# Reordering Vector-engine work around the attention output inside the mixer slots, and narrowing the Tensor engine's wait before the next head's projections

A Trainium2 kernel in raw Bass, reviewed for correctness before it was run.

## The reference

~~~python
import math
import jax
import jax.numpy as jnp
from jax import lax
import numpy as np
D_MODEL = 1024
BATCH = 1
SEQ = 512
DEPTH = 2
GRID_W = 64
CTX_LEN = 256
EPS = 1e-6
SSD_HEADS = 6
SSD_HEAD_DIM = 64
SSD_INNER = SSD_HEADS * SSD_HEAD_DIM
SSD_GROUPS = 2
SSD_STATE = 128
SSD_CONV = 4
SSD_CHUNK = 128
XBC_DIM = SSD_INNER + 2 * SSD_GROUPS * SSD_STATE
MLA_HEADS = 6
Q_LORA = 256
KV_LORA = 256
QK_NOPE = 64
QK_ROPE = 32
V_HEAD = 64
QK_DIM = QK_NOPE + QK_ROPE
MLA_OUT = MLA_HEADS * V_HEAD
ROPE_THETA = 10000.0
ROPE_PAIRS = QK_ROPE // 4
Q_BLOCK = 128
POOL_WINDOWS = (2, 4, 8, 16)
POOL_GROUPS = len(POOL_WINDOWS)
POOL_GROUP_DIM = 64
POOL_DIM = POOL_GROUPS * POOL_GROUP_DIM
MIX_DIM = SSD_INNER + MLA_OUT + POOL_DIM
D_FF = 4 * D_MODEL
OFF_Z = 0
OFF_XBC = OFF_Z + SSD_INNER
OFF_DT = OFF_XBC + XBC_DIM
OFF_QA = OFF_DT + 2 * SSD_HEADS
OFF_KVA = OFF_QA + Q_LORA
OFF_KROPE = OFF_KVA + KV_LORA
OFF_POOL = OFF_KROPE + QK_ROPE
IN_COLS = OFF_POOL + POOL_DIM
kernel_name = "hybrid_ssd_mla_pool_diffusion_block"
def rmsnorm(u, w):
    uf = u.astype(jnp.float32)
    y = uf * lax.rsqrt(jnp.mean(uf * uf, axis=-1, keepdims=True) + EPS)
    return (y * w.astype(jnp.float32)).astype(u.dtype)
def adaln(cond, mod_w, mod_b):
    m = jax.nn.silu(cond) @ mod_w + mod_b
    return jnp.split(m[..., None, :], 6, axis=-1)
def modulate(h, shift, scale):
    return h * (1.0 + scale) + shift
def squared_relu_mlp(h, w1, w2):
    return jnp.square(jax.nn.relu(h @ w1)) @ w2
def axial_rope_tables(n):
    rows = n // GRID_W
    row = jnp.repeat(jnp.arange(rows, dtype=jnp.float32), GRID_W)
    col = jnp.tile(jnp.arange(GRID_W, dtype=jnp.float32), rows)
    inv_freq = ROPE_THETA ** (-jnp.arange(ROPE_PAIRS, dtype=jnp.float32) / ROPE_PAIRS)
    ang = jnp.stack([row[:, None] * inv_freq, col[:, None] * inv_freq], axis=1)
    return jnp.cos(ang), jnp.sin(ang)
def apply_axial_rope(u, cos, sin):
    shp = u.shape
    ur = u.astype(jnp.float32).reshape(shp[:-1] + (2, 2, ROPE_PAIRS))
    u1, u2 = ur[..., 0, :], ur[..., 1, :]
    bshape = (shp[1],) + (1,) * (u.ndim - 3) + (2, ROPE_PAIRS)
    cos = cos.reshape(bshape)
    sin = sin.reshape(bshape)
    out = jnp.stack([u1 * cos - u2 * sin, u2 * cos + u1 * sin], axis=-2)
    return out.reshape(shp).astype(u.dtype)
def depthwise_conv_centred(u, w, b):
    k = w.shape[0]
    out = lax.conv_general_dilated(u, w[:, None, :].astype(u.dtype), (1,), [((k - 1) // 2, k // 2)],
                                   dimension_numbers=('NWC', 'WIO', 'NWC'),
                                   feature_group_count=u.shape[-1])
    return out + b
def ssd_inputs(proj, conv_w, conv_b, dt_bias):
    bsz, n = proj.shape[:2]
    z = proj[..., OFF_Z:OFF_XBC]
    xbc = jax.nn.silu(depthwise_conv_centred(proj[..., OFF_XBC:OFF_DT], conv_w, conv_b))
    xs = xbc[..., :SSD_INNER].reshape(bsz, n, SSD_HEADS, SSD_HEAD_DIM)
    bm = xbc[..., SSD_INNER:SSD_INNER + SSD_GROUPS * SSD_STATE].reshape(bsz, n, SSD_GROUPS, SSD_STATE)
    cm = xbc[..., SSD_INNER + SSD_GROUPS * SSD_STATE:].reshape(bsz, n, SSD_GROUPS, SSD_STATE)
    dt_raw = proj[..., OFF_DT:OFF_QA].astype(jnp.float32).reshape(bsz, n, 2, SSD_HEADS)
    dt = jax.nn.softplus(dt_raw + dt_bias.astype(jnp.float32))
    return z, xs, bm, cm, dt
def segsum_exp(a):
    l = a.shape[-1]
    cs = jnp.cumsum(a, axis=-1)
    diff = cs[..., :, None] - cs[..., None, :]
    mask = jnp.tril(jnp.ones((l, l), dtype=bool))
    return jnp.exp(jnp.where(mask, diff, -jnp.inf))
def ssd_chunked_scan(xs, dt, a, b_mat, c_mat, h0):
    f32 = jnp.float32
    bsz, n = xs.shape[:2]
    nc = n // SSD_CHUNK
    r = SSD_HEADS // SSD_GROUPS
    dt = dt.astype(f32)
    x = (xs.astype(f32) * dt[..., None]).reshape(bsz, nc, SSD_CHUNK, SSD_GROUPS, r, SSD_HEAD_DIM)
    adt = jnp.moveaxis((dt * a.astype(f32)).reshape(bsz, nc, SSD_CHUNK, SSD_GROUPS, r), 2, -1)
    bm = b_mat.astype(f32).reshape(bsz, nc, SSD_CHUNK, SSD_GROUPS, SSD_STATE)
    cm = c_mat.astype(f32).reshape(bsz, nc, SSD_CHUNK, SSD_GROUPS, SSD_STATE)
    a_cs = jnp.cumsum(adt, axis=-1)
    l_mat = segsum_exp(adt)
    cb = jnp.einsum('bclgn,bcsgn->bcgls', cm, bm)
    y_diag = jnp.einsum('bcgrls,bcsgrp->bclgrp', cb[:, :, :, None] * l_mat, x)
    decay_to_end = jnp.exp(a_cs[..., -1:] - a_cs)
    chunk_states = jnp.einsum('bclgn,bcgrl,bclgrp->bcgrpn', bm, decay_to_end, x)
    chunk_decay = jnp.exp(a_cs[..., -1])
    def carry_step(h, inp):
        s_c, d_c = inp
        return h * d_c[..., None, None] + s_c, h
    h_init = h0.astype(f32).reshape(bsz, SSD_GROUPS, r, SSD_HEAD_DIM, SSD_STATE)
    h_last, h_in = lax.scan(carry_step, h_init,
                            (jnp.moveaxis(chunk_states, 1, 0), jnp.moveaxis(chunk_decay, 1, 0)))
    h_in = jnp.moveaxis(h_in, 0, 1)
    y_off = jnp.einsum('bclgn,bcgrpn,bcgrl->bclgrp', cm, h_in, jnp.exp(a_cs))
    y = (y_diag + y_off).reshape(bsz, n, SSD_HEADS, SSD_HEAD_DIM)
    return y, h_last.reshape(bsz, SSD_HEADS, SSD_HEAD_DIM, SSD_STATE)
def ssd_bidirectional(xs, bm, cm, dt, a, h0_fwd, h0_bwd):
    flip = lambda t: jnp.flip(t, axis=1)
    y_f, h_f = ssd_chunked_scan(xs, dt[:, :, 0], a[0], bm, cm, h0_fwd)
    y_b, h_b = ssd_chunked_scan(flip(xs), flip(dt[:, :, 1]), a[1], flip(bm), flip(cm), h0_bwd)
    return y_f + flip(y_b), h_f, h_b
def ssd_output(y, xs, z, d_skip, norm_w):
    bsz, n = y.shape[:2]
    y = y + xs.astype(jnp.float32) * d_skip.astype(jnp.float32)[:, None]
    g = (y.reshape(bsz, n, SSD_INNER) * jax.nn.silu(z.astype(jnp.float32)))
    g = g.reshape(bsz, n, SSD_GROUPS, SSD_INNER // SSD_GROUPS)
    g = g * lax.rsqrt(jnp.mean(g * g, axis=-1, keepdims=True) + EPS)
    return (g.reshape(bsz, n, SSD_INNER) * norm_w.astype(jnp.float32)).astype(z.dtype)
def mla_qkv(proj, q_a_norm_w, w_q_b, kv_a_norm_w, w_kv_b, rope):
    bsz, n = proj.shape[:2]
    cq = rmsnorm(proj[..., OFF_QA:OFF_KVA], q_a_norm_w)
    q = (cq @ w_q_b).reshape(bsz, n, MLA_HEADS, QK_DIM)
    ckv = rmsnorm(proj[..., OFF_KVA:OFF_KROPE], kv_a_norm_w)
    k_rope = proj[..., OFF_KROPE:OFF_POOL]
    kv = (ckv @ w_kv_b).reshape(bsz, n, MLA_HEADS, QK_NOPE + V_HEAD)
    k_nope, v = kv[..., :QK_NOPE], kv[..., QK_NOPE:]
    q_nope, q_rope = q[..., :QK_NOPE], q[..., QK_NOPE:]
    if rope is not None:
        cos, sin = rope
        q_rope = apply_axial_rope(q_rope, cos, sin)
        k_rope = apply_axial_rope(k_rope, cos, sin)
    q = jnp.concatenate([q_nope, q_rope], axis=-1)
    k = jnp.concatenate([k_nope, jnp.broadcast_to(k_rope[:, :, None, :], (bsz, n, MLA_HEADS, QK_ROPE))], axis=-1)
    return q, k, v
def attend(q, k, v):
    s = jnp.einsum('bqhd,bkhd->bhqk', q, k, preferred_element_type=jnp.float32) * (QK_DIM ** -0.5)
    p = jax.nn.softmax(s, axis=-1).astype(v.dtype)
    return jnp.einsum('bhqk,bkhd->bqhd', p, v)
def attend_blocked(q, k, v):
    bsz, n, h, dq = q.shape
    qb = jnp.moveaxis(q.reshape(bsz, n // Q_BLOCK, Q_BLOCK, h, dq), 1, 0)
    out = lax.map(lambda qi: attend(qi, k, v), qb)
    return jnp.moveaxis(out, 0, 1).reshape(bsz, n, h, v.shape[-1])
def multiscale_pool(u, pool_w, pool_scale):
    bsz, n, _ = u.shape
    uf = u.astype(jnp.float32)
    cs = jnp.pad(jnp.cumsum(uf, axis=1), ((0, 0), (1, 0), (0, 0)))
    t = jnp.arange(n)
    outs = []
    for gi, w in enumerate(POOL_WINDOWS):
        sl = slice(gi * POOL_GROUP_DIM, (gi + 1) * POOL_GROUP_DIM)
        lo = jnp.clip(t - w // 2, 0, n)
        hi = jnp.clip(t + w - w // 2, 0, n)
        csg = cs[..., sl]
        mean = (jnp.take(csg, hi, axis=1) - jnp.take(csg, lo, axis=1)) / (hi - lo).astype(jnp.float32)[:, None]
        outs.append(mean - uf[..., sl])
    d = jnp.stack(outs, axis=2)
    y = jnp.einsum('blgc,gcd->blgd', d, pool_w.astype(jnp.float32)).reshape(bsz, n, POOL_DIM)
    return (y * pool_scale.astype(jnp.float32)).astype(u.dtype)
def hybrid_layer(x, ctx, c, c_ctx, rope, mod_w, mod_b, norm1_w, norm2_w, w_in, conv_w, conv_b,
                 dt_bias, a_log, ssd_d, ssd_norm_w, q_a_norm_w, w_q_b, kv_a_norm_w, w_kv_b,
                 pool_w, pool_scale, w_out, w_mlp1, w_mlp2, update_ctx):
    bsz, n, _ = x.shape
    m = ctx.shape[1]
    sh1, sc1, g1, sh2, sc2, g2 = adaln(c, mod_w, mod_b)
    csh1, csc1, cg1, csh2, csc2, cg2 = adaln(c_ctx, mod_w, mod_b)
    px = modulate(rmsnorm(x, norm1_w), sh1, sc1) @ w_in
    pc = modulate(rmsnorm(ctx, norm1_w), csh1, csc1) @ w_in
    a = -jnp.exp(a_log.astype(jnp.float32))
    zc, xsc, bmc, cmc, dtc = ssd_inputs(pc, conv_w, conv_b, dt_bias)
    zx, xsx, bmx, cmx, dtx = ssd_inputs(px, conv_w, conv_b, dt_bias)
    h_zero = jnp.zeros((bsz, SSD_HEADS, SSD_HEAD_DIM, SSD_STATE), jnp.float32)
    yc, hf_ctx, hb_ctx = ssd_bidirectional(xsc, bmc, cmc, dtc, a, h_zero, h_zero)
    yx, _, _ = ssd_bidirectional(xsx, bmx, cmx, dtx, a, hf_ctx, hb_ctx)
    ssd_x = ssd_output(yx, xsx, zx, ssd_d, ssd_norm_w)
    qc, kc, vc = mla_qkv(pc, q_a_norm_w, w_q_b, kv_a_norm_w, w_kv_b, None)
    qx, kx, vx = mla_qkv(px, q_a_norm_w, w_q_b, kv_a_norm_w, w_kv_b, rope)
    attn_x = attend_blocked(qx, jnp.concatenate([kx, kc], axis=1), jnp.concatenate([vx, vc], axis=1))
    pool_x = multiscale_pool(px[..., OFF_POOL:], pool_w, pool_scale)
    mix_x = jnp.concatenate([ssd_x, attn_x.reshape(bsz, n, MLA_OUT), pool_x], axis=-1) @ w_out
    x = x + g1 * mix_x
    x = x + g2 * squared_relu_mlp(modulate(rmsnorm(x, norm2_w), sh2, sc2), w_mlp1, w_mlp2)
    if update_ctx:
        ssd_c = ssd_output(yc, xsc, zc, ssd_d, ssd_norm_w)
        attn_c = attend(qc, kc, vc).reshape(bsz, m, MLA_OUT)
        pool_c = multiscale_pool(pc[..., OFF_POOL:], pool_w, pool_scale)
        mix_c = jnp.concatenate([ssd_c, attn_c, pool_c], axis=-1) @ w_out
        ctx = ctx + cg1 * mix_c
        ctx = ctx + cg2 * squared_relu_mlp(modulate(rmsnorm(ctx, norm2_w), csh2, csc2), w_mlp1, w_mlp2)
    return x, ctx
def setup_inputs(seed: int = 0) -> dict:
    key = jax.random.key(seed)
    ks = jax.random.split(key, 32)
    f32 = jnp.float32
    def nrm(k, shape, scale):
        return jax.random.normal(k, shape, f32) * scale
    def gain(k, shape):
        return 1.0 + 0.02 * jax.random.normal(k, shape, f32)
    dt0 = jnp.exp(jax.random.uniform(ks[11], (DEPTH, 2, SSD_HEADS), f32, math.log(1e-3), math.log(1e-1)))
    return {
        "x": nrm(ks[0], (BATCH, SEQ, D_MODEL), 1.0),
        "c": nrm(ks[1], (BATCH, D_MODEL), 1.0),
        "ctx": nrm(ks[2], (BATCH, CTX_LEN, D_MODEL), 1.0),
        "c_ctx": nrm(ks[3], (D_MODEL,), 1.0),
        "mod_w": nrm(ks[4], (DEPTH, D_MODEL, 6 * D_MODEL), 0.5 * D_MODEL ** -0.5),
        "mod_b": nrm(ks[5], (DEPTH, 6 * D_MODEL), 0.01),
        "norm1_w": gain(ks[6], (DEPTH, D_MODEL)),
        "norm2_w": gain(ks[7], (DEPTH, D_MODEL)),
        "w_in": nrm(ks[8], (DEPTH, D_MODEL, IN_COLS), D_MODEL ** -0.5),
        "conv_w": nrm(ks[9], (DEPTH, SSD_CONV, XBC_DIM), SSD_CONV ** -0.5),
        "conv_b": nrm(ks[10], (DEPTH, XBC_DIM), 0.01),
        "dt_bias": dt0 + jnp.log(-jnp.expm1(-dt0)),
        "a_log": jnp.log(jax.random.uniform(ks[12], (DEPTH, 2, SSD_HEADS), f32, 1.0, 16.0)),
        "ssd_d": 1.0 + 0.1 * jax.random.normal(ks[13], (DEPTH, SSD_HEADS), f32),
        "ssd_norm_w": gain(ks[14], (DEPTH, SSD_INNER)),
        "q_a_norm_w": gain(ks[15], (DEPTH, Q_LORA)),
        "w_q_b": nrm(ks[16], (DEPTH, Q_LORA, MLA_HEADS * QK_DIM), Q_LORA ** -0.5),
        "kv_a_norm_w": gain(ks[17], (DEPTH, KV_LORA)),
        "w_kv_b": nrm(ks[18], (DEPTH, KV_LORA, MLA_HEADS * (QK_NOPE + V_HEAD)), KV_LORA ** -0.5),
        "pool_w": nrm(ks[19], (DEPTH, POOL_GROUPS, POOL_GROUP_DIM, POOL_GROUP_DIM), POOL_GROUP_DIM ** -0.5),
        "pool_scale": gain(ks[20], (DEPTH, POOL_DIM)),
        "w_out": nrm(ks[21], (DEPTH, MIX_DIM, D_MODEL), MIX_DIM ** -0.5),
        "w_mlp1": nrm(ks[22], (DEPTH, D_MODEL, D_FF), D_MODEL ** -0.5),
        "w_mlp2": nrm(ks[23], (DEPTH, D_FF, D_MODEL), D_FF ** -0.5),
        "final_norm_w": gain(ks[24], (D_MODEL,)),
    }
def reference(x, c, ctx, c_ctx, mod_w, mod_b, norm1_w, norm2_w, w_in, conv_w, conv_b, dt_bias, a_log,
              ssd_d, ssd_norm_w, q_a_norm_w, w_q_b, kv_a_norm_w, w_kv_b, pool_w, pool_scale, w_out,
              w_mlp1, w_mlp2, final_norm_w):
    rope = axial_rope_tables(x.shape[1])
    for i in range(DEPTH):
        x, ctx = hybrid_layer(x, ctx, c, c_ctx, rope, mod_w[i], mod_b[i], norm1_w[i], norm2_w[i], w_in[i],
                              conv_w[i], conv_b[i], dt_bias[i], a_log[i], ssd_d[i], ssd_norm_w[i],
                              q_a_norm_w[i], w_q_b[i], kv_a_norm_w[i], w_kv_b[i], pool_w[i], pool_scale[i],
                              w_out[i], w_mlp1[i], w_mlp2[i], update_ctx=(i < DEPTH - 1))
    return rmsnorm(x, final_norm_w)
_drawn_inputs = setup_inputs
def setup_inputs(seed=0):
    import zlib
    import numpy as np
    out = dict(_drawn_inputs(seed))
    spreads = {}
    factors = {'ctx': 4.965,
     'norm1_w': 6.753,
     'norm2_w': 4.511,
     'conv_b': 64.0,
     'ssd_d': 64.0,
     'ssd_norm_w': 51.283,
     'q_a_norm_w': 8.0,
     'w_q_b': 2.685,
     'kv_a_norm_w': 8.0,
     'pool_scale': 8.0,
     'final_norm_w': 8.204}
    for name, (base, spread) in spreads.items():
        noise = np.random.default_rng([zlib.crc32(name.encode()), seed]).standard_normal(out[name].shape)
        drawn = base * np.exp(spread * noise) if base else spread * noise
        out[name] = jnp.asarray(drawn.astype(out[name].dtype))
    for name, factor in factors.items():
        out[name] = (out[name] * factor).astype(out[name].dtype)
    return out
~~~

## The kernel before

This version passed the check below.

Parts that the change does not touch are left out, as marked.

~~~python
from contextlib import ExitStack
import concourse.bass as bass
from concourse import mybir
F32 = mybir.dt.float32
F32R = mybir.dt.float32r
BF16 = mybir.dt.bfloat16
ALU = mybir.AluOpType
ACT = mybir.ActivationFunctionType
AX = mybir.AxisListType
P = 128
D_MODEL, SEQ, CTX_LEN, DEPTH = 1024, 512, 256, 2
T = SEQ + CTX_LEN
KB = D_MODEL // P
EPS = 1e-6
HEADS, HD, GROUPS, STATE = 6, 64, 2, 128
INNER = HEADS * HD
GH = HEADS // GROUPS
GW = GH * HD
QK_NOPE, QK_ROPE, V_HEAD = 64, 32, 64
QK_DIM = QK_NOPE + QK_ROPE
LORA = 256
D_FF = 4 * D_MODEL
NCH = T // P
XCH = SEQ // P
GAP = 8
XO = GAP
CO = GAP + SEQ + GAP
ROW = CO + CTX_LEN + GAP
SPAN = CO + CTX_LEN - XO
B_MISC, B_KVA, B_XS, B_B, B_C, B_QA, B_Z, B_POOL = 0, 1, 3, 6, 8, 10, 12, 15
NBLK = 17
CTX_BLOCKS = B_C
B_ATT = B_KVA
IN_PANELS, OUT_PANELS, FF_GROUPS = NBLK, KB, 4
LAYER_PANELS = IN_PANELS + OUT_PANELS + FF_GROUPS * 2 * KB
MOD_PANELS = 6 * KB
SH1, SC1, G1, SH2, SC2, G2 = range(6)
MOD_EARLY = KB
MOD_START = KB
MOD_IN = IN_PANELS + 1
MOD_OUT = 2 * (OUT_PANELS - 1)
MOD_PER_GROUP = MOD_PANELS // FF_GROUPS
FIRST_IN = MOD_START
FIRST_OUT = FIRST_IN + MOD_IN
FIRST_MLP = FIRST_OUT + MOD_OUT
PV = {}
# ... lines 47 to 51 left out
NPV = _at
CV = {}
# ... lines 54 to 58 left out
NCV = _at
# ... lines 60 to 63 left out
def build(nc, panels, mod_early, mod_late, x_in, cond_in, cond_rows, params, final_w, consts, masks, wqb_in, wkvb_in, poolw_in, out):
    ctx = ExitStack()
    with ctx:
# ... lines 67 to 125 left out
        DTN = NCH * 2 * HEADS
# ... lines 127 to 129 left out
        g = [ctx.enter_context(nc.psum_tensor(f"g{i}", [P, 1024], F32)) for i in range(2)]
        m01 = ctx.enter_context(nc.psum_tensor("m01", [P, 1024], F32))
        pair = ctx.enter_context(nc.psum_tensor("pair", [P, 1024], F32))
        pd, pmod = pair[:, 0:512], pair[:, 512:1024]
        def sem(name):
            return ctx.enter_context(nc.semaphore(name))
# ... lines 136 to 161 left out
        S = [{**both_layers, **{n: sem(f"{n}_{L}") for n in names}} for L in range(DEPTH)]
# ... lines 163 to 179 left out
        RUN_OUT, RUN_MLP = [1, 2 + FF_GROUPS], [2, 3 + FF_GROUPS]
        NORM_RUN = [0, RUN_OUT[0], RUN_MLP[0] + FF_GROUPS - 1, RUN_OUT[1], RUN_MLP[1] + FF_GROUPS - 1]
        NORMS = 2 * DEPTH + 1
        first_panel = [L * LAYER_PANELS for L in range(DEPTH)]
        LAST_PANEL = DEPTH * LAYER_PANELS - 1
        CODES = ((B_KVA, "kva_norm"), (B_QA, "qa_norm"))
        MIX = (B_Z, B_Z + 1, B_Z + 2, B_ATT, B_ATT + 1, B_ATT + 2, B_POOL, B_POOL + 1)
        MIX_ORDER = (0, 1, 2, 6, 7, 3, 4, 5)
# ... lines 188 to 195 left out
        BACK = (5, 4, 3, 2, 1)
        FORW = (4, 5, 0, 1, 2, 3)
# ... lines 198 to 214 left out
        def kchunks(c):
            return range(NCH) if c < XCH else range(XCH, NCH)
        def prepares(L, t):
            us = units(L)
            if t < len(us) and us[t][0] + 1 < HEADS and us[t][1] < 2:
                return us[t][0] + 1, us[t][1]
            return None, None
        DTI = {n: i for i, ns in enumerate((("v",), ("mag",), ("e",), ("den",), ("s",), ("s2", "csn"), ("poly", "w"), ("dt",),
# ... lines 223 to 298 left out
        def _(pool):
# ... lines 300 to 360 left out
            def ropes(L):
                s = S[L]
                R = slice(QK_NOPE, QK_DIM)
# ... lines 364 to 384 left out
        def _(act):
            A = nc.scalar.activation
# ... lines 387 to 391 left out
            def hi_part(n, i=0, stride=0):
# ... lines 393 to 395 left out
                A(w_hi[:, n % 2], w_raw[:, n % 2], ACT.Copy).then_inc(hi_ready, 1)
            def square(run, m, W, n=None, i=0, stride=0):
                if n is not None:
                    act.wait_ge(psum_free, 1 + n + 1 + stride * i)
# ... lines 400 to 451 left out
            def code_rstd(L, j):
# ... lines 453 to 456 left out
                W = T if len(block_parts(L, CODES[j][0])) > 1 else SEQ
# ... lines 458 to 486 left out
            def mixer(L):
# ... lines 488 to 502 left out
                nq = n_out // P
                def prepare(h, stage):
                    if stage == 0:
                        act.wait_ge(s["q_ready"], h + 1)
# ... lines 507 to 535 left out
                sl = slices(L)
                def tiles(c, seen, gr):
                    for d in range(2):
                        t = 4 * seen + 2 * gr + d
                        act.wait_ge(s["r_ready"], t + 1)
                        if t >= 2:
                            act.wait_ge(s["m_ready"], t - 1)
                        if t >= 4 and t % 4 == 0:
                            act.wait_ge(s["ytok_ready"], seen)
                        for hh in range(GH):
                            h = GH * gr + hh
# ... lines 547 to 683 left out
        def _(dve):
            TT, TS, STT = nc.vector.tensor_tensor, nc.vector.tensor_scalar, nc.vector.scalar_tensor_tensor
# ... lines 686 to 690 left out
            def lo_part(n, i=0, stride=0):
                dve.wait_ge(hi_ready, n + 1 + stride * i)
                TT(w_lo[:, n % 2], w_raw[:, n % 2], w_hi[:, n % 2].bitcast(F32), ALU.subtract).then_inc(lo_ready, 1)
            def modulation(L, seg0, seg1, used):
                dve.wait_ge(mod_step, used)
# ... lines 696 to 708 left out
            def add_square(run, m, W, i=0):
# ... lines 710 to 712 left out
                if m >= 2:
                    dve.wait_ge(sq_added, (KB - 1) * run + m - 1 + (KB - 1) * i)
                TT(rstd[:, 0:W], rstd[:, 0:W], sq[:, m % 2, 0:W], ALU.add).then_inc(sq_added, 1)
            def norm(v, L, which):
                shift = (SH1 if which == 1 else SH2) * KB
# ... lines 718 to 724 left out
                for k in range(KB):
# ... lines 726 to 728 left out
                    STT(out=act_lo[:, k, 0:SEQ], in0=tmp[:, k % 2, 0:SEQ], scalar=modv[:, L, shift + k, 0:1],
                        in1=act_hi[:, k, 0:SEQ].bitcast(F32), op0=ALU.add, op1=ALU.subtract).then_inc(norm_lo, 1)
            def evacuate_in(n, blk, L, i=0, stride=0):
                dve.wait_ge(panel_used, 1 + n + 1 + stride * i)
# ... lines 733 to 735 left out
            def conv_taps(L, b):
# ... lines 737 to 740 left out
                for tap, shift in ((0, -1), (2, 1), (3, 2)):
                    ins = STT(out=w, in0=proj[:, B_XS + b, XO + shift:XO + shift + n], scalar=p_(L, "conv_w", 7 * tap + b),
                              in1=w, op0=ALU.mult, op1=ALU.add)
                    if tap < 3:
                        link(ins)
                ins.then_inc(s["conv_acc"], 1)
            def small(L):
                s = S[L]
                dve.wait_ge(s["dt_tp"], before(L, "dt_tp") + 1)
                link(TT(by_chunk("v").rearrange("p c d h -> p c (d h)"), pd[:, 0:DTN].rearrange("p (c j) -> p c j", c=NCH),
                        p_(L, "dt_bias", 0, 12).rearrange("p (c j) -> p c j", c=1).broadcast_to([P, NCH, 12]), ALU.add))
                dve.sem_inc(s["dt_pre"], 1)
                dve.wait_ge(s["dt_exp"], before(L, "dt_exp") + 2)
                link(TS(dv("den"), dv("e"), 2.0, None, ALU.add))
                link(nc.vector.reciprocal(dv("den"), dv("den")))
                link(TT(dv("s"), dv("e"), dv("den"), ALU.mult))
                link(TT(dv("s2"), dv("s"), dv("s"), ALU.mult))
                link(TS(dv("poly"), dv("s2"), 1.0 / 15, None, ALU.mult))
                for odd in (13, 11, 9, 7, 5, 3):
                    link(STT(out=dv("poly"), in0=dv("poly"), scalar=1.0 / odd, in1=dv("s2"), op0=ALU.add, op1=ALU.mult))
                link(STT(out=dv("poly"), in0=dv("poly"), scalar=1.0, in1=dv("s"), op0=ALU.add, op1=ALU.mult))
                link(TS(dv("v"), dv("v"), 0.0, None, ALU.max))
                link(STT(out=dv("dt"), in0=dv("poly"), scalar=2.0, in1=dv("v"), op0=ALU.mult, op1=ALU.add))
                STT(out=dv("adt").rearrange("p (c j) -> p c j", c=NCH), in0=dv("dt").rearrange("p (c j) -> p c j", c=NCH),
                    scalar=-1.0, in1=a_exp[:, L, :].rearrange("p (c j) -> p c j", c=1).broadcast_to([P, NCH, 12]),
                    op0=ALU.mult, op1=ALU.mult).then_inc(s["adt_ready"], 1)
                dve.wait_ge(s["cs_ready"], before(L, "cs_ready") + 1)
                link(TS(dv("csn"), pd[:, 128:200], -1.0, None, ALU.mult))
                for d in range(2):
                    ins = TT(by_dir("w")[:, d], pd[:, 200:272].rearrange("p (c d h) -> p d c h", c=NCH, d=2)[:, d],
                             by_dir("csn")[:, d], ALU.add)
                ins.then_inc(s["cs_neg"], 1)
                dve.wait_ge(s["cs_exp"], before(L, "cs_exp") + 3)
                for d in range(2):
                    link(TT(by_dir("w")[:, d], by_dir("e")[:, d], by_chunk("dt").rearrange("p c d h -> p d c h")[:, d], ALU.mult))
            def per_head(ap):
                return ap.rearrange("p (h j) -> p h j", j=1).broadcast_to([P, HEADS, HD])
            def by_head(ap):
                return ap.rearrange("p (h j) -> p h j", j=HD)
            def weigh(L, n):
# ... lines 781 to 784 left out
                if n:
                    dve.wait_ge(s["st_ready"], n)
                TT(by_head(xw[:]), by_head(tok[:, c, 0:INNER]), per_head(by_dir("w")[:, d, c, :]), ALU.mult)\
                    .then_inc(s["xw_ready"], 1)
            def code_norm(L, j):
                s = S[L]
                b0, w = CODES[j]
                dve.wait_ge(s["crstd_ready"], j + 1)
                for b in range(2):
                    for part in block_parts(L, b0):
                        (a, z), (pa, pz) = part_columns(part)
                        ins = STT(out=proj[:, b0 + b, pa:pz], in0=proj[:, b0 + b, pa:pz], scalar=p_(L, w, b),
                                  in1=rstd[:, a:z], op0=ALU.mult, op1=ALU.mult)
                ins.then_inc(s["code_ready"], 1)
            def mixer(L):
                s = S[L]
                n_out = out_tokens(L)
                small(L)
                dve.wait_ge(s["tok_ready"], NCH)
                weigh(L, 0)
                us = units(L)
                sl = slices(L)
                def tiles(c, seen, gr):
                    dve.wait_ge(s["cb_ready"], seen + 1)
                    if seen:
                        dve.wait_ge(s["m_used"], seen)
                    for d in range(2):
                        dve.wait_ge(s["e_ready"], 4 * seen + 2 * gr + d + 1)
                        for hh in range(GH):
                            h = GH * gr + hh
                            ins = STT(out=M[:, gr, d, hh * P:(hh + 1) * P], in0=E[:, d, hh * P:(hh + 1) * P],
                                      scalar=by_chunk("dt")[:, c, d, h:h + 1], in1=pd[:, gr * P:(gr + 1) * P],
                                      op0=ALU.mult, op1=ALU.mult)
                        ins.then_inc(s["m_ready"], 1)
                    dve.wait_ge(s["m_ready"], 4 * seen + 2 * gr + 2)
                    TT(M[:, gr, 0], M[:, gr, 0], M[:, gr, 1], ALU.add).then_inc(s["m_sum"], 1)
                def forward(j, c):
                    dve.wait_ge(s["st_ready"], len(BACK) + j + 1)
                    if j == 0:
                        link(nc.vector.tensor_copy(hf[:], pd[:, 0:INNER]))
                    else:
                        link(TT(by_head(hf[:]), by_head(hf[:]), per_head(by_chunk("mag")[:, c, 0, :]), ALU.mult))
                        link(TT(hf[:], hf[:], pd[:, 0:INNER], ALU.add))
                    dve.sem_inc(s["hf_ready"], 1)
                    weigh(L, len(BACK) + j + 1)
                def group_norm(b):
                    dve.wait_ge(s["grstd_ready"], b + 1)
                    for part in out_parts(L):
                        (a, z), (pa, pz) = part_columns(part)
                        ins = STT(out=proj[:, B_Z + b, pa:pz], in0=proj[:, B_Z + b, pa:pz], scalar=p_(L, "ssd_norm", b),
                                  in1=rstd[:, a:z], op0=ALU.mult, op1=ALU.mult)
                    ins.then_inc(s["ssd_done"], 1)
                def slice_work(kind, *x):
                    if kind == "back":
                        j, c = x
                        dve.wait_ge(s["st_ready"], j + 1)
                        src = (pd, pmod)[j % 2][:, 0:INNER]
                        if j == 0:
                            link(nc.vector.tensor_copy(hb(c - 1), src))
                        else:
                            link(TT(by_head(hb(c - 1)), by_head(hb(c)), per_head(by_chunk("mag")[:, c, 1, :]), ALU.mult))
                            link(TT(hb(c - 1), hb(c - 1), src, ALU.add))
                        dve.sem_inc(s["hb_ready"], 1)
                        weigh(L, j + 1)
                    elif kind == "state":
                        forward(*x)
                    elif kind == "tiles0":
                        tiles(x[1], x[2], 0)
                    elif kind == "tiles1":
                        tiles(x[1], x[2], 1)
                    elif kind == "sum":
                        j, c, seen = x
                        y = ytok[:]
                        if seen:
                            dve.wait_ge(s["yt_ready"], seen)
                        link(TT(by_head(y), by_head(tok[:, c, 0:INNER]), per_head(p_(L, "ssd_d", 0, HEADS)), ALU.mult))
                        dve.wait_ge(s["yoff_ready"], seen + 1)
                        dve.wait_ge(s["m_used"], seen + 1)
                        for d in range(2):
                            if (d == 0 and j > 0) or (d == 1 and c < NCH - 1):
                                link(TT(by_head(E[:, d, :]), by_head(m01[:, 512 * d:512 * d + INNER]),
                                        per_head(by_dir("ecs")[:, d, c, :]), ALU.mult))
                                link(TT(y, y, E[:, d, :], ALU.add))
                        link(TT(y, y, pmod[:, 0:INNER], ALU.add))
                        dve.sem_inc(s["ytok_ready"], 1)
                    elif kind == "gate":
                        j, c, seen = x
                        if j < NCH - 1:
                            forward(j, c)
                    elif kind == "norm1":
                        group_norm(0)
                    elif kind == "norm2":
                        group_norm(1)
                        group_norm(2)
                def slice_end(kind, *x):
                    if kind == "gate":
                        j, c, seen = x
                        dve.wait_ge(s["yt_ready"], seen + 1)
                        dve.wait_ge(s["z_done"], before(L, "z_done") + 3)
                        zz = proj[:, B_Z:B_Z + 3, chunk_at(c):chunk_at(c) + P]
                        TT(zz, pmod[:, 0:3 * P].rearrange("p (b t) -> p b t", b=3), zz, ALU.mult).then_inc(s["gated"], 1)
                for t in slots(L):
                    if t < len(us):
                        lo = 0 if us[t][1] < XCH else SEQ
                        dve.wait_ge(s["s_ready"], t + 1)
                        link(nc.vector.tensor_reduce(sm[:, t % 2, 2:3], g[0][:, lo:T], AX.X, ALU.max))
                        TS(sm[:, t % 2, 0:1], sm[:, t % 2, 2:3], -float(QK_DIM) ** -0.5, None, ALU.mult).then_inc(s["max_ready"], 1)
                    if 1 <= t <= len(us):
                        h, c = us[t - 1]
                        dve.wait_ge(s["pt_ready"], t)
                        if t >= 2:
                            dve.wait_ge(s["pv_ready"], t - 1)
                        if c < XCH:
                            nc.vector.tensor_copy(PT[:, 0:XCH, :], g[1][:, 0:SEQ]).then_inc(s["pt_dve"], 1)
                        else:
                            dve.sem_inc(s["pt_dve"], 1)
                        link(nc.vector.reciprocal(sm[:, (t - 1) % 2, 3:4], sm[:, (t - 1) % 2, 1:2]))
                    for work in sl[t:t + 1]:
                        slice_work(*work)
                    if 1 <= t <= len(us):
                        dve.wait_ge(s["pv_ready"], t)
                        TS(ao[:, c, h * V_HEAD:(h + 1) * V_HEAD], g[1][:, T:T + V_HEAD], sm[:, (t - 1) % 2, 3:4], None, ALU.mult)\
                            .then_inc(s["ao_ready"], 1)
                    for work in sl[t:t + 1]:
                        slice_end(*work)
# ... lines 910 to 915 left out
                for n, k in enumerate(MIX_ORDER):
                    dve.wait_ge(s["mix_hi"], n + 1)
                    for part in out_parts(L):
                        (a, z), (pa, pz) = part_columns(part)
                        ins = TT(act_lo[:, k, a:z], proj[:, MIX[k], pa:pz], act_hi[:, k, a:z].bitcast(F32), ALU.subtract)
                    ins.then_inc(s["mix_lo"], 1)
            def block_product(q, i=0, stride=0):
                if q:
                    dve.wait_ge(mod_step, q + stride * i)
                dve.wait_ge(mod_loaded[q % 2], 16 * (q // 2 + 1) + 8 * stride * i)
                layer = int(q >= FIRST_MLP)
                m = q if q < FIRST_IN else q + KB if q < FIRST_MLP else q - FIRST_MLP
                for v in range(2):
# ... lines 929 to 931 left out
                ins.then_inc(mod_step, 1)
            def add_gated(L, n, gate, m, i=0, stride=0):
                dve.wait_ge(panel_used, 1 + n + 1 + stride * i)
                for part in out_parts(L):
                    (a, z), _ = part_columns(part)
                    ins = STT(out=xres[:, m, a:z], in0=g[n % 2][:, a:z], scalar=modv[:, L, gate * KB + m, part:part + 1],
                              in1=xres[:, m, a:z], op0=ALU.mult, op1=ALU.add)
                ins.then_inc(psum_free, 1)
            def mlp(L):
# ... lines 941 to 944 left out
                def group(i, ex, last):
                    for j in range(KB):
# ... lines 947 to 952 left out
                        dve.wait_ge(hid_ready, m + 1 + KB * i)
                        dve.sem_inc(psum_free, 1)
                        dve.wait_ge(hid_hi, m + 1 + KB * i)
                        TT(h_lo[:, j, 0:n_out], sq[:, j % 2, 0:n_out], h_hi[:, j, 0:n_out].bitcast(F32), ALU.subtract)\
                            .then_inc(hid_lo, 1)
                        lo_part(n0 + j + 2 + ex, i, S2)
# ... lines 959 to 1040 left out
        def _(pe):
            mm = nc.tensor.matmul
            def begin(n, free_ctx, i=0, stride=0):
                pe.wait_ge(lo_ready, n + 1 + stride * i)
                if n > 1 or stride:
                    pe.wait_ge(psum_free, 1 + max(n - 1, 0) + stride * i)
                    if free_ctx is not None:
                        pe.wait_ge(ctx_free, free_ctx + stride * i)
            def products(n, m, k, rhs, want_ctx):
                s = n % 2
                rhs_hi, rhs_lo = rhs
                for term, (w, r) in enumerate(((w_hi, rhs_hi), (w_hi, rhs_lo), (w_lo, rhs_hi))):
                    st, sp_ = m == 0 and term == 0, m == KB - 1 and term == 2
                    ins = mm(g[s][:, 0:SEQ], w[:, s, k, :], r[:, k, 0:SEQ], start=st, stop=sp_)
                    if want_ctx:
                        ins = mm(g[s][:, SEQ:T], w[:, s, k, :], r[:, k, SEQ:T], start=st, stop=sp_)
                return ins
            act_split, hid_split = (act_hi, act_lo), (h_hi, h_lo)
            def panel(n, rhs, want_ctx, free_ctx=None, ready=None, i=0, stride=0):
                begin(n, free_ctx, i, stride)
                for k in range(KB):
                    if ready is not None:
                        ready(k)
                    ins = products(n, k, k, rhs, want_ctx)
                ins.then_inc(panel_used, 1)
            def two_panels(n, rhs, want_ctx, ready, free_ctx=(None, None), i=0, stride=0, order=range(KB)):
                begin(n, free_ctx[0], i, stride)
                for m, k in enumerate(order):
# ... lines 1069 to 1082 left out
            def norm_sums(v):
                W = T if v < 2 * DEPTH - 1 else SEQ
# ... lines 1085 to 1098 left out
            def turn_chunk(L, c):
                s = S[L]
                pe.wait_ge(s["conv_done"], 5)
                if c:
                    pe.wait_ge(s["tok_ready"], c)
                else:
                    pe.wait_ge(s["crstd_ready"], 2)
                for b in range(5):
                    ins = nc.tensor.transpose(m01[:, b * P:(b + 1) * P], proj[:, B_XS + b, chunk_at(c):chunk_at(c) + P], ident)
                ins.then_inc(s["tok_tp"], 1)
            def mixer(L):
                s = S[L]
                n_out = out_tokens(L)
                first = first_panel[L]
                pe.wait_ge(psum_free, 1 + first + IN_PANELS)
                pe.wait_ge(ctx_free, ctx_seen(L, NBLK - 1))
                for c in range(NCH):
                    ins = nc.tensor.transpose(pd[:, 12 * c:12 * c + 12], proj[0:12, B_MISC, chunk_at(c):chunk_at(c) + P],
                                              ident[0:12, 0:12])
                ins.then_inc(s["dt_tp"], 1)
                def value(c):
                    if c >= 2:
                        pe.wait_ge(s["v_done"], c - 1)
                    for k in range(2):
                        ins = mm(value_bank(c), proj[:, B_KVA + k, chunk_at(c):chunk_at(c) + P],
                                 wkvb[:, k, :].rearrange("p (h j) -> p h j", j=P)[:, :, QK_NOPE:P], start=(k == 0), stop=(k == 1))
                    ins.then_inc(s["v_ready"], 1)
                def prepare(h, stage):
                    if stage == 0:
                        for part in out_parts(L):
                            (a, z), (pa, pz) = part_columns(part)
                            for k in range(2):
                                ins = mm(g[1][:, a:z], wqb[:, k, h * P:(h + 1) * P], proj[:, B_QA + k, pa:pz],
                                         start=(k == 0), stop=(k == 1))
                        ins.then_inc(s["q_ready"], 1)
                    else:
                        pe.wait_ge(s["swapped"], h + 2)
                        for part in parts:
                            (a, z), (pa, pz) = part_columns(part)
                            for k in range(2):
                                ins = mm(g[1][0:QK_NOPE, a:z], wkvb[:, k, h * P:h * P + QK_NOPE], proj[:, B_KVA + k, pa:pz],
                                         start=(k == 0), stop=(k == 1))
                        ins.then_inc(s["k_ready"], 1)
                pe.wait_ge(s["code_ready"], 2)
                pe.wait_ge(s["q_loaded"], 16)
                prepare(0, 0)
                pe.wait_ge(s["kv_loaded"], 16)
                for c in range(3, NCH):
                    turn_chunk(L, c)
                    value(c - 3)
                    if c == 3:
                        prepare(0, 1)
                pe.wait_ge(s["adt_ready"], before(L, "adt_ready") + 1)
                adt = by_chunk("adt")
                mm(pd[:, 128:164], c_("from"), adt[:, :, 0, :], start=True, stop=True)
                mm(pd[:, 164:200], c_("upto"), adt[:, :, 1, :], start=True, stop=True)
                mm(pd[:, 200:272], ones, dv("adt"), start=True, stop=True).then_inc(s["cs_ready"], 1)
                for c in range(3, NCH):
                    value(c)
                def bank_free(h, stage):
                    if stage == 0:
                        pe.wait_ge(s["swapped"], h + 2)
                    else:
                        pe.wait_ge(s["k_copied"], h + 1)
                def state(c, n, dst):
                    pe.wait_ge(s["xw_ready"], n + 1)
                    for gr in range(GROUPS):
                        ins = mm(dst[:, gr * GW:(gr + 1) * GW], tok[:, c, INNER + gr * P:INNER + (gr + 1) * P],
                                 xw[:, gr * GW:(gr + 1) * GW], start=True, stop=True)
                    ins.then_inc(s["st_ready"], 1)
                def tiles(c, seen, gr):
                    for d in range(2):
                        t = 4 * seen + 2 * gr + d
                        if t >= 2:
                            pe.wait_ge(s["e_ready"], t - 1)
                        for hh in range(GH):
                            h = GH * gr + hh
                            o = m01[:, 512 * d + hh * P:512 * d + (hh + 1) * P]
                            mm(o, adt[:, c, d, h:h + 1].broadcast_to([P, P]), c_("from") if d == 0 else c_("upto"),
# ... lines 1178 to 1182 left out
                def group_sums(done):
                    for part in out_parts(L):
                        (a, z), (pa, pz) = part_columns(part)
                        mid = (pd, pmod)[part][:, 0:z - a]
                        w0, w1 = wide[:, 0, pa:pz], wide[:, 1, pa:pz]
                        if done == 0:
# ... lines 1189 to 1198 left out
                def slice_work(kind, *x):
                    if kind == "back":
                        j, c = x
                        if j >= 2:
                            pe.wait_ge(s["hb_ready"], j - 1)
                        state(c, j, (pd, pmod)[j % 2])
                    elif kind == "state":
                        j, c = x
                        if j:
# ... lines 1208 to 1210 left out
                        state(c, len(BACK) + j, pd)
                    elif kind == "tiles0":
                        j, c, seen = x
                        if j:
                            pe.wait_ge(s["hf_ready"], j)
                        pe.wait_ge(s["hb_ready"], len(BACK))
                        cols = slice(chunk_at(c), chunk_at(c) + P)
                        for gr in range(GROUPS):
                            ins = mm(pd[:, gr * P:(gr + 1) * P], proj[:, B_B + gr, cols], proj[:, B_C + gr, cols], start=True, stop=True)
                        ins.then_inc(s["cb_ready"], 1)
                        if seen:
                            pe.wait_ge(s["ytok_ready"], seen)
                        tiles(c, seen, 0)
                    elif kind == "tiles1":
                        tiles(x[1], x[2], 1)
                    elif kind == "sum":
# ... lines 1227 to 1229 left out
                        for d in range(2):
                            if (d == 0 and j > 0) or (d == 1 and c < NCH - 1):
                                h = hf[:] if d == 0 else hb(c)
                                for gr in range(GROUPS):
                                    ins = mm(m01[:, 512 * d + gr * GW:512 * d + (gr + 1) * GW], proj[:, B_C + gr, cols],
                                             h[:, gr * GW:(gr + 1) * GW], start=True, stop=True)
                        ins.then_inc(s["yoff_ready"], 1)
                        pe.wait_ge(s["m_sum"], 2 * seen + 2)
                        if seen:
                            pe.wait_ge(s["gated"], seen)
                        for h in range(HEADS):
                            ins = mm(pmod[:, h * HD:(h + 1) * HD], M[:, h // GH, 0, (h % GH) * P:(h % GH + 1) * P],
                                     tok[:, c, h * HD:(h + 1) * HD], start=True, stop=True)
                        ins.then_inc(s["m_used"], 1)
                    elif kind == "gate":
                        j, c, seen = x
                        if j < NCH - 1:
                            state(c, len(BACK) + j, pd)
                def slice_end(kind, *x):
                    if kind == "gate":
                        j, c, seen = x
                        pe.wait_ge(s["ytok_ready"], seen + 1)
                        for b in range(3):
                            ins = nc.tensor.transpose(pmod[:, b * P:(b + 1) * P], ytok[:, b * P:(b + 1) * P], ident)
                        ins.then_inc(s["yt_ready"], 1)
                    elif kind == "norm0":
                        pe.wait_ge(s["gsq_ready"], 1)
                        group_sums(0)
                    elif kind == "norm1":
                        pe.wait_ge(s["gsq_ready"], 2)
                        pe.wait_ge(s["grstd_ready"], 1)
                        group_sums(1)
                    elif kind in ("pool0", "pool1"):
                        b = int(kind[4:])
                        pe.wait_ge(s["pool_sum"], b + 1)
                        pe.wait_ge(s["poolw_loaded"], 16)
# ... lines 1266 to 1279 left out
                for t in slots(L):
# ... lines 1281 to 1286 left out
                        for a, z in ((0, SEQ), (SEQ, T)) if c < XCH else ((SEQ, T),):
                            ins = mm(g[0][:, a:z], qT[0:QK_DIM, h % 2, c * P:(c + 1) * P], kT[0:QK_DIM, h % 2, a:z],
                                     start=True, stop=True)
                        ins.then_inc(s["s_ready"], 1)
                    if 1 <= t <= len(us):
                        h, c = us[t - 1]
                        pe.wait_ge(s["p_ready"], t)
                        if t >= 2:
                            pe.wait_ge(s["ao_ready"], t - 1)
                        if prepares(L, t - 1)[0] is not None:
                            bank_free(*prepares(L, t - 1))
                        for kc in kchunks(c):
                            ins = nc.tensor.transpose(g[1][:, kc * P:(kc + 1) * P], Pm[:, (t - 1) % 2, kc * P:(kc + 1) * P], ident)
                        ins.then_inc(s["pt_ready"], 1)
                    for work in sl[t:t + 1]:
                        slice_work(*work)
                    if 1 <= t <= len(us):
                        h, c = us[t - 1]
                        pe.wait_ge(s["pt_act"], t)
                        pe.wait_ge(s["pt_dve"], t)
                        for kc in kchunks(c):
                            ins = mm(g[1][:, T:T + V_HEAD], PT[:, kc, :], vtok[:, kc, h * V_HEAD:(h + 1) * V_HEAD],
                                     start=(kc == kchunks(c)[0]), stop=(kc == NCH - 1))
                        ins.then_inc(s["pv_ready"], 1)
                    for work in sl[t:t + 1]:
                        slice_end(*work)
                    if prepares(L, t)[0] is not None:
                        if t:
                            pe.wait_ge(s["ao_ready"], t)
                        prepare(*prepares(L, t))
                pe.wait_ge(s["ao_ready"], len(us))
                for c in range(nq):
                    if c >= 4:
                        pe.wait_ge(s["at_dve" if c % 2 else "at_act"], c // 2 - 1)
                    for b in range(3):
                        ins = nc.tensor.transpose(at_bank(c)[:, b * P:(b + 1) * P], ao[:, c, b * P:(b + 1) * P], ident)
                    ins.then_inc(s["at_ready"], 1)
                pe.wait_ge(s["at_act"], (nq + 1) // 2)
                pe.wait_ge(s["at_dve"], nq // 2)
            def norm_block(v):
                def ready(k):
                    pe.wait_ge(norm_lo, KB * v + k + 1)
                    if v < 2 * DEPTH - 1:
                        pe.wait_ge(ctx_lo, KB * v + k + 1)
                return ready
            def mix_block(L):
                def ready(k):
                    pe.wait_ge(S[L]["mix_lo"], k + 1)
                return ready
            pe.wait_ge(const_loaded, 64)
            pe.wait_ge(cond_ready, 3)
            for b in range(2):
                pe.wait_ge(early_loaded[b], 16)
                for q in range(b * MOD_EARLY // 2, (b + 1) * MOD_EARLY // 2):
                    early_mod(q)
            for L in range(DEPTH):
                first = first_panel[L]
# ... lines 1344 to 1348 left out
                with pe.Fori(0, CTX_BLOCKS // 4) as i:
                    two_panels(in0, act_split, True, norm_block(2 * L), (in_ctx(0), in_ctx(1)), i, 4)
                    for j in range(2, 4):
                        panel(in0 + j, act_split, True, in_ctx(j), None, i, 4)
                for j in range(CTX_BLOCKS, IN_PANELS):
                    panel(in0 + j, act_split, both, in_ctx(j) if both else None)
                    if j in (8, 12):
                        code_sums(L, (j - 8) // 4)
# ... lines 1357 to 1364 left out
                with pe.Fori(0, FF_GROUPS) as i:
# ... lines 1366 to 1368 left out
                    for j in range(2, 2 * KB):
                        if j < KB:
                            panel(n0 + j, act_split, both, i=i, stride=2 * KB)
                        else:
                            panel(n0 + j, hid_split, both, ready=hidden if j == KB else None, i=i, stride=2 * KB)
            norm_sums(2 * DEPTH)
def kernel(**inputs):
# ... lines 1376 to 1389 left out
    partner = np.where(half == 0, f + pairs, f - pairs)
    off_dt = 2 * INNER + 2 * GROUPS * STATE
    off_qa = off_dt + 2 * HEADS
    off_rope = off_qa + 2 * LORA
# ... lines 1394 to 1472 left out
    for name in arrays:
        arrays[name] = np.ascontiguousarray(arrays[name])
        args.append(nc.dram_tensor(name, arrays[name].shape, mybir.dt.from_np(arrays[name].dtype), kind="ExternalInput").ap())
    args.append(nc.dram_tensor("out", (P, KB, SEQ), F32, kind="ExternalOutput").ap())
# ... lines 1477 to 1480 left out
~~~

## The change

The mixer interleaves one attention unit and one slice of the SSD scan in each slot, and the attention output `ao` gates the next unit. The change takes two pieces of Vector work off that path: the sum of the two directions' tiles in `M`, and the last addition into `ytok`. Both now run in `slice_end`, after `ao` is written. On the Tensor engine, `prepare` no longer waits for `ao_ready` before its first part. It waits only before the part that shares a PSUM bank with the attention output being read.

~~~diff
--- before.py
+++ after.py
@@ -815,10 +815,8 @@
                             ins = STT(out=M[:, gr, d, hh * P:(hh + 1) * P], in0=E[:, d, hh * P:(hh + 1) * P],
                                       scalar=by_chunk("dt")[:, c, d, h:h + 1], in1=pd[:, gr * P:(gr + 1) * P],
                                       op0=ALU.mult, op1=ALU.mult)
                         ins.then_inc(s["m_ready"], 1)
-                    dve.wait_ge(s["m_ready"], 4 * seen + 2 * gr + 2)
-                    TT(M[:, gr, 0], M[:, gr, 0], M[:, gr, 1], ALU.add).then_inc(s["m_sum"], 1)
                 def forward(j, c):
                     dve.wait_ge(s["st_ready"], len(BACK) + j + 1)
                     if j == 0:
                         link(nc.vector.tensor_copy(hf[:], pd[:, 0:INNER]))
@@ -858,16 +856,13 @@
                         if seen:
                             dve.wait_ge(s["yt_ready"], seen)
                         link(TT(by_head(y), by_head(tok[:, c, 0:INNER]), per_head(p_(L, "ssd_d", 0, HEADS)), ALU.mult))
                         dve.wait_ge(s["yoff_ready"], seen + 1)
-                        dve.wait_ge(s["m_used"], seen + 1)
                         for d in range(2):
                             if (d == 0 and j > 0) or (d == 1 and c < NCH - 1):
                                 link(TT(by_head(E[:, d, :]), by_head(m01[:, 512 * d:512 * d + INNER]),
                                         per_head(by_dir("ecs")[:, d, c, :]), ALU.mult))
                                 link(TT(y, y, E[:, d, :], ALU.add))
-                        link(TT(y, y, pmod[:, 0:INNER], ALU.add))
-                        dve.sem_inc(s["ytok_ready"], 1)
                     elif kind == "gate":
                         j, c, seen = x
                         if j < NCH - 1:
                             forward(j, c)
@@ -876,9 +871,16 @@
                     elif kind == "norm2":
                         group_norm(1)
                         group_norm(2)
                 def slice_end(kind, *x):
-                    if kind == "gate":
+                    if kind in ("tiles0", "tiles1"):
+                        seen, gr = x[2], int(kind[5:])
+                        dve.wait_ge(s["m_ready"], 4 * seen + 2 * gr + 2)
+                        TT(M[:, gr, 0], M[:, gr, 0], M[:, gr, 1], ALU.add).then_inc(s["m_sum"], 1)
+                    elif kind == "sum":
+                        dve.wait_ge(s["m_used"], x[2] + 1)
+                        TT(ytok[:], ytok[:], pmod[:, 0:INNER], ALU.add).then_inc(s["ytok_ready"], 1)
+                    elif kind == "gate":
                         j, c, seen = x
                         dve.wait_ge(s["yt_ready"], seen + 1)
                         dve.wait_ge(s["z_done"], before(L, "z_done") + 3)
                         zz = proj[:, B_Z:B_Z + 3, chunk_at(c):chunk_at(c) + P]
@@ -1122,20 +1124,24 @@
                     for k in range(2):
                         ins = mm(value_bank(c), proj[:, B_KVA + k, chunk_at(c):chunk_at(c) + P],
                                  wkvb[:, k, :].rearrange("p (h j) -> p h j", j=P)[:, :, QK_NOPE:P], start=(k == 0), stop=(k == 1))
                     ins.then_inc(s["v_ready"], 1)
-                def prepare(h, stage):
+                def prepare(h, stage, read=None):
                     if stage == 0:
                         for part in out_parts(L):
                             (a, z), (pa, pz) = part_columns(part)
+                            if part and read:
+                                pe.wait_ge(s["ao_ready"], read)
                             for k in range(2):
                                 ins = mm(g[1][:, a:z], wqb[:, k, h * P:(h + 1) * P], proj[:, B_QA + k, pa:pz],
                                          start=(k == 0), stop=(k == 1))
                         ins.then_inc(s["q_ready"], 1)
                     else:
                         pe.wait_ge(s["swapped"], h + 2)
                         for part in parts:
                             (a, z), (pa, pz) = part_columns(part)
+                            if part and read:
+                                pe.wait_ge(s["ao_ready"], read)
                             for k in range(2):
                                 ins = mm(g[1][0:QK_NOPE, a:z], wkvb[:, k, h * P:h * P + QK_NOPE], proj[:, B_KVA + k, pa:pz],
                                          start=(k == 0), stop=(k == 1))
                         ins.then_inc(s["k_ready"], 1)
@@ -1310,11 +1316,9 @@
                         ins.then_inc(s["pv_ready"], 1)
                     for work in sl[t:t + 1]:
                         slice_end(*work)
                     if prepares(L, t)[0] is not None:
-                        if t:
-                            pe.wait_ge(s["ao_ready"], t)
-                        prepare(*prepares(L, t))
+                        prepare(*prepares(L, t), t)
                 pe.wait_ge(s["ao_ready"], len(us))
                 for c in range(nq):
                     if c >= 4:
                         pe.wait_ge(s["at_dve" if c % 2 else "at_act"], c // 2 - 1)
~~~

## The check

The check is the build for the chip, then a run in the instruction-level simulator with its race detector on. The run must end, and the outputs must be finite and agree with the reference within bounds. The ways it can end:

A. it passes
B. a data race: two accesses to the same memory (SBUF, PSUM or DRAM) that nothing orders, a PSUM bank conflict among them
C. a semaphore race: a wait that different increments can meet, or an increment or clear that is not ordered with a wait and can change what the wait sees
D. deadlock or hang: instructions wait on each other for ever, whether the build finds the cycle, the simulator stops, or the run times out
E. NaN or inf turns up in an output or on the way
F. wrong values: finite, but they differ from the reference by more than the check allows
G. a read of memory that was never written or still holds another tile's data, or an access out of bounds
H. the build refuses the kernel: no space, an operand or instruction that the hardware rules do not allow, or a check of the builder such as low-precision accumulation
I. the chip stops the program with an error

## The review, before the run

**`g[1]` under the narrowed wait (highest risk).** `g[1]` spans two banks, columns 0–511 and 512–1023.
- The Vector engine reads `g[1][:, T:T + V_HEAD]`, columns 768–831, which is the second bank.
- Part 0 of `prepare` writes columns 0–511, a different bank, so it may overlap that read. The PSUM page of the Trainium skill says accesses to different banks do not collide.
- Part 1 writes columns 512–767, which shares the bank. It keeps `pe.wait_ge(s["ao_ready"], read)` with `read = t`, the old value.
- Earlier readers of `g[1]` include the `PT` copies, and `pt_dve` and `pt_act` are awaited before the PV product of the same slot. ACT's reads of earlier projections are covered by `bank_free` before the transposes.
- At `t = 0`, `read` is falsy. The old `if t:` also skipped that wait, and no attention output exists yet.

**Layer 1, stage 0.** If `out_parts` yields only part 0, this call never waits on `ao_ready`. The next write to the second bank is the transposes of slot t+1, behind `pe.wait_ge(s["ao_ready"], t - 1)`. With the slot number raised by one, that asks for t. Only the score product into `g[0]` lies between. Slots with chunk 2 or more never had the end-of-slot wait, so `g[0]` cannot have depended on it.

**`M`.**
- The sum still waits `m_ready` at `4 * seen + 2 * gr + 2`. `int(kind[5:])` gives 0 or 1, and `x[2]` is `seen`.
- `m_sum` reaches 2·seen+1 after `tiles0` and 2·seen+2 after `tiles1`. PE asks for `2 * seen + 2` one slot later, in `sum`.
- The next overwrite of `M` waits `m_used >= seen`, which implies that PE had already seen `m_sum`.

**`ytok` and `pmod`.**
- The partial sums in `slice_work` all go through `link`, so the deferred add has its operand.
- It waits `m_used` at seen+1 before reading `pmod`.
- `then_inc` raises `ytok_ready` on completion and replaces the linked add followed by `sem_inc`. The count is still one per chunk.
- PE next overwrites `pmod` in `gate`, after `ytok_ready, seen + 1`. The following Y product waits `gated`.
- The next Vector write to `ytok` waits `yt_ready`, which follows PE's read.
- The add may now overlap PE's `state` product in the next slot. That product writes `pd`, the other bank of `pair`.

**`E` and `m01`.** The scratch write into `E` follows the `m_ready` wait in the `tiles1` slot end, so the earlier reads are complete. ACT rewrites `E` only after `ytok_ready, seen`. PE rewrites `m01` only after its own `ytok_ready` wait. Moving `m_used` later loses no ordering for either, because PE touches no `E` and `yoff_ready` covers `m01`.

**Deadlock.** In a `sum` slot, PE needs `m_sum` from the Vector engine's previous slot. It then issues `m_used` and PV. The Vector engine needs `yoff_ready`, which comes earlier in PE's slice, then `pv_ready`, then `m_used`. PE has issued `m_used` before `pv_ready`, so the moved wait is already met. In a `gate` slot, PE waits for `ytok_ready` from the previous Vector slot. ACT's wait on `m_ready` is served inside `slice_work`, which still issues it. No cycle appears.

**Numerics and legality.** The order of additions is unchanged. The deferred add has one PSUM input and one SBUF input, both starting at partition 0. No new buffer or shape appears.

**Least trusted place.** The part-0 write in `prepare` beside the live read of the second bank deserves the least trust. It rests on `part_columns` splitting at `SEQ`; the deferred add into `ytok` rests on no omitted slice using `pmod` between `sum` and `gate`. The indexing `g[1][:, a:z]`, the 512-column bank limit and `(pd, pmod)[part]` all support integer parts split at 512.

Chances: A 91%, B 4%, C 1%, D 2%, E 0.3%, F 1%, G 0.3%, H 0.3%, I 0.1%.

Forecast: A

## The result

The version passed the check.

## Which parts matter

Each of these was run through the same check:

- the change without its part at lines 819 to 820 (from `dve.wait_ge(s["m_ready"], 4 * seen + 2 * gr + 2)`) of the kernel before: failed with a data race ("RaceCondition: Single-core race (core 0) / READ(M_81) without proper synchronization with prior op WRITE(M_81) which is DVE instruction #214, but this READ is only synchronized with DVE instructions through #213. / Prior Instruction I-3385 : DVE TensorTensor wait:S[m_ready_0]>=2 out=[dt.float32@M_81_set:[[1536, 128], [1, 384]]] in=[dt.float32@M_81_set:[[1536, 128], [1, 384]], dt.float32@M_81_set+384:[[1536, 128], [1, 384]]] op=AluOpType.add  update:S[m_sum_0]++1")
- the change without its part at lines 868 to 880 (from `link(TT(y, y, pmod[:, 0:INNER], ALU.add))`) of the kernel before: deadlocked ("DeadlockException: Deadlock detected! / simulate(): machine quiescent with 36 timeline(s) still parked — deadlock: /   core 0 I-1256: parked on SemWait { wait: SyncWait { sync_type: semaphore, id: 179, ant_name: Some("k_ready_0"), wait_mode: sem_ge_imm, wait_value: Some(3), wait_reg: None }, receive_overhead_ns: 8 }")
- the change without its part at lines 1138 to 1316 (from `for k in range(2):`) of the kernel before: passed the check

## Why

**The part-0 write beside the attention output.** `prepare` now writes `g[1][:, 0:SEQ]` while the Vector engine may still read `g[1][:, T:T + V_HEAD]`, columns 768 to 831.
- The four PSUM tensors printed are each `[P, 1024]` F32, which is 4 KiB per partition. Together they take all 16 KiB, so the halves of `g[1]` are two whole banks.
- Columns 0 to 511 are one bank, and the read is in the other. No ordering is needed between them.
- The `PT` copies out of `g[1]` are closed by `pe.wait_ge(s["pt_act"], t)` and `pe.wait_ge(s["pt_dve"], t)`, which come before the PV product of the same slot. Reads of a projection prepared in the slot before are left to `bank_free`, in front of the transposes.

**The part-1 write.** Columns 512 to 767 share the bank being read. `pe.wait_ge(s["ao_ready"], read)` with `read = t` is the old wait at the old value, now in front of this part only. A smaller value, or in layer 0 the wait on one stage only, could let the write meet the read. Neither was run.
- When only part 0 is written, the next writer of the second bank is the transpose of the next slot. Its `pe.wait_ge(s["ao_ready"], t - 1)` then asks for the same count.
- The run without lines 1138 to 1316 restores the full wait and passes `read` as None. It passed, so the Vector reordering stands without the narrowed wait. It does not show that the part-1 wait is needed.

**The sum of the tiles in `M`.** The add must happen once, after both directions are written. In `slice_end` it keeps `dve.wait_ge(s["m_ready"], 4 * seen + 2 * gr + 2)`, so the writes of `M` are complete.
- The run that kept the old add in `tiles` had two adds for each group. It failed with a race on `M_81`. The printed prior instruction waits `m_ready_0` at 2, which is `seen` 0 and `gr` 0. A second copy waits for the same count, which does not cover the first copy's write. The message does not name the READ, but one synchronized only through #213 fits that second copy; queue order on one engine was then not accepted as ordering.
- The run without lines 868 to 880 has the opposite slip. The add is gone from `tiles` and is not yet in `slice_end`, so no printed line raises `m_sum`. In PE's order, `yoff_ready` is raised first, then comes `pe.wait_ge(s["m_sum"], 2 * seen + 2)`, with `m_used` and PV behind it. That wait has no holder: the increment is missing, and no cycle is needed. The quoted parked wait, `k_ready_0` at 3, fits a PE stopped before the key projection of head 2. The message prints only that one of 36.

**The last addition into `ytok`.** `dve.wait_ge(s["m_used"], x[2] + 1)` moved together with the read of `pmod`. PE issues `m_used` in its `sum` slice before PV, so the Vector engine, which has already waited `pv_ready`, finds it met.
- The partial sum in `ytok` was finished under `link`.
- `ytok_ready` rises when the add completes, once per chunk, and PE waits for `seen + 1` before it transposes `ytok` into `pmod`.
- Leaving the `m_used` wait in `slice_work` would give back the early stall. Dropping it from `slice_end` would leave the read of `pmod` resting on the `pv_ready` wait of the same slot, which PE raises after `m_used`. Neither was run. In the run without lines 868 to 880 that wait was absent too, but PE was parked before the Y product, so the run says nothing about it.

**Open.** `part_columns`, `slices`, `link` and ACT's readers of `g[1]` lie partly in lines left out. No run shows whether the change saves time.

## On a chip

The pass leaves open whether TensorE's part-0 write and the Vector engine's read, in two banks of `g[1]`, really overlap cleanly in time on a chip. The PSUM page of the Trainium skill reports that pairs of engines on different banks ran clean with correct outputs on trn2; this kernel was not run there. Nothing shown says whether the reordering makes it faster.

## The review in hindsight

The deciding step was the bank argument: "Part 0 of `prepare` writes columns 0–511, a different bank, so it may overlap that read", together with the layer-1 case where the next slot's `ao_ready` wait takes over. The pass agrees with it.

The deadlock paragraph was right that `m_used` is issued before `pv_ready`. The `M` paragraph counted `m_sum` correctly for one add per group; in the two failing runs a doubled add raced on `M`, and a missing add left `m_sum` unraised and hung.

One small gap: the review stated that `g[1]` spans two banks, columns 0–511 and 512–1023, without showing why. Support was at hand, since four tensors of 4 KiB fill PSUM exactly, which fixes the bank boundary inside `g[1]` at column 512. That does not settle where `part_columns` splits, which the review was right to mark as an inference.

## What to carry to other kernels

When work is moved later in an engine's stream, move its wait, its operands and its increment together, and check that exactly one copy is left. In the runs above a second copy raced with the first on the same engine, and a lost copy left the kernel in deadlock. When a wait is narrowed to part of a PSUM tensor, sort the writes by bank and keep the wait before each write that shares a bank with the live read; the PSUM page says to guard by bank, not by address. Check also which other accesses the removed wait was ordering.
